# A change to a kernel

A Trainium2 kernel in raw Bass. Each change is traced through the code before it is run; then its result is given, and at the end why.

## The inputs

From the reference program:

~~~python
D_MODEL = 1024
BATCH = 1
SEQ = 512
DEPTH = 2
N_MIXERS = 2
N_META = 16
N_S5_LAYERS = (DEPTH + N_MIXERS - 1) // N_MIXERS
N_ATTN_LAYERS = DEPTH // N_MIXERS
S5_GROUP = 16
S5_GROUPS = D_MODEL // S5_GROUP
S5_STATE = 64
DT_MIN = 1e-3
DT_MAX = 1e-1
DA_HEADS = 8
DA_HEAD_DIM = D_MODEL // DA_HEADS // 2
DA_V_DIM = 2 * DA_HEAD_DIM
ROPE_THETA = 10000.0
Q_BLOCK = 128
D_FF = 256 * ((int(8 * D_MODEL / 3) + 255) // 256)
CONV_WIDTH = 3
EPS = 1e-6
kernel_name = "hybrid_s5_diffattn_convffn"
~~~

The reference program's inputs, by name, type and shape:

~~~text
x: float32 [1, 512, 1024]
meta_tokens: float32 [16, 1024]
norm_mix_gain: float32 [2, 1024]
norm_ffn_gain: float32 [2, 1024]
s5_a_re: float32 [1, 64, 64]
s5_a_im: float32 [1, 64, 64]
s5_log_dt: float32 [1, 64]
s5_b_re: float32 [1, 64, 64, 16]
s5_b_im: float32 [1, 64, 64, 16]
s5_c_re: float32 [1, 64, 16, 64]
s5_c_im: float32 [1, 64, 16, 64]
s5_d: float32 [1, 1024]
s5_w_glu: float32 [1, 1024, 2048]
s5_b_glu: float32 [1, 2048]
attn_w_qkv: float32 [1, 1024, 3072]
attn_lambda: float32 [1, 4, 64]
attn_subln_gain: float32 [1, 128]
attn_w_o: float32 [1, 1024, 1024]
ffn_w_up: float32 [2, 1024, 5632]
ffn_conv_w: float32 [2, 3, 5632]
ffn_conv_b: float32 [2, 5632]
ffn_w_down: float32 [2, 2816, 1024]
final_norm_gain: float32 [1024]
~~~

## The kernel

This version passes the check below. Parts that the changes do not touch are left out, as marked.

~~~python
import math
from contextlib import ExitStack
import numpy as np
import concourse.bass as bass
from concourse import mybir
F32 = mybir.dt.float32
F32R = mybir.dt.float32r
ACT = mybir.ActivationFunctionType
ALU = mybir.AluOpType
AX = mybir.AxisListType
P = 128
D = 1024
CT = D // P
META = 16
SEQ = 512
L = META + SEQ
# ... lines 17 to 19 left out
G, NST, GC = 64, 64, 16
T = 8
NK = L // T
BG = P // GC
HEADS, HD = 8, 64
LAMBDA_INIT = 0.8 - 0.6 * math.exp(-0.3 * 1)
CONV_W, CONV_B, GAIN_MIX, GAIN_FFN, B_GLU, SUBLN = 0, 264, 352, 368, 384, 400
PV_COLS = 401
U_GLU, U_UP0, U_DN0, U_QKV, U_WO, U_UP1, U_DN1, U_END = 0, 16, 60, 84, 108, 116, 160, 184
ALL = ((0, 264), (264, 264))
FROM12 = ((12, 258), (270, 258))
FROM16 = ((16, 256), (272, 256))
# ... lines 32 to 38 stand in the diff
TWO_PI = 2.0 * math.pi
PI_A = 6.28125
PI_B = float(np.float32(round((TWO_PI - PI_A) * 2 ** 21) / 2 ** 21))
PI_C = float(np.float32(TWO_PI - PI_A - PI_B))
PI_MAX = 3.1415925
FREE = 1
def shape_constants():
    eye = np.eye(P, dtype=np.float32)
    swap64 = np.roll(eye, 64, axis=0)
    swap32 = np.zeros((P, P), np.float32)
    for p in range(P):
# ... lines 50 to 62 stand in the diff
    def __call__(self, ins):
        ins.then_inc(self.sem, 1)
        self.k += 1
        self.eng.wait_ge(self.sem, self.base + self.k)
    def enter(self, i, steps):
        self.start, self.steps = self.base + self.k, steps
        self.base, self.k = i * steps + self.start, 0
    def leave(self, rounds):
        assert self.k == self.steps, (self.k, self.steps)
        self.base, self.k = self.start + rounds * self.steps, 0
def build(nc, inp, out):
    ds = bass.ds
    consts = nc.inline_tensor(shape_constants(), name="shape_constants").ap()
    ctx = ExitStack()
    with ctx:
        def sem(name):
            return ctx.enter_context(nc.semaphore(name))
        top = [0]
        def at(name, shape, dt, offset=None):
# ... lines 82 to 90 left out
        O_ACTH = top[0]
# ... lines 92 to 95 left out
        wH = at("wH", [P, 4, 8, P], F32R)
        O_WL = top[0]
        wL = at("wL", [P, 4, 8, P], F32R)
        O_WH = O_WL - 4096
        cst = at("cst", [P, 514], F32)
        PV = at("PV", [P, PV_COLS], F32)
        O_SCR = top[0]
        ones = at("ones", [P, P], F32)
        rstd = at("rstd", [P, L], F32)
# ... lines 105 to 110 left out
        tiny = at("tiny", [P, 640], F32)
# ... lines 112 to 114 left out
        qk = at("qk", [P, 4, L], F32, offset=O_ACTH)
        qk0 = at("qk0", [P, 2 * HEADS, META], F32, offset=O_ACTH + 4 * L)
        O_VTOK = O_ACTH + 4 * L + 2 * HEADS * META
        vtok = at("vtok", [P, NT, D], F32, offset=O_VTOK)
        O_OT = O_VTOK + NT * D
        oH = at("oH", [P, CT, L], F32R, offset=O_OT)
        oL = at("oL", [P, CT, L], F32R, offset=O_OT + CT * L)
        o_att = [O_OT + 2 * CT * L]
        def att(name, shape, dt=F32):
            t = at(name, shape, dt, offset=o_att[0])
            words = int(np.prod(shape[1:])) * mybir.dt.size(dt) // 4
            o_att[0] += -(-words // 8) * 8
            assert o_att[0] <= O_ACTL + FT * L
            return t
# ... lines 129 to 143 stand in the diff
        ytok = at("ytok", [P, SEQ // P, D], F32, offset=O_HG)
        ysq = at("ysq", [P, P], F32, offset=O_HG + 4 * D)
        END = (229344 - WORDS0) // 4
        assert top[0] <= END, (top[0], END)
        ident, swap64, swap32, mask = (cst[:, i * P:(i + 1) * P] for i in range(4))
        sgn, nsgn = cst[:, 512:513], cst[:, 513:514]
        ps = ctx.enter_context(nc.psum_tensor("ps", [P, 8, 512], F32))
        def pspan(slot, spans):
            return ps[:, 2 * slot:2 * slot + 2, 0:spans[0][1]]
        def span(ap, spans):
            t0, w = spans[0]
            return ap[:, t0:t0 + 2 * w].rearrange("p (a b) -> p a b", a=2)
        ps_row = ps[:, :, :].rearrange("p b t -> p (b t)")
        def score_base(i):
# ... lines 158 to 179 stand in the diff
        w_used = sem("w_used")
        glu_w = inp["s5_w_glu"]
        qkv_w, wo_w = inp["attn_w_qkv"], inp["attn_w_o"]
        up_w, down_w = inp["ffn_w_up"], inp["ffn_w_down"]
        def cols(mat, c0, r0=0, nk=8):
            return mat[r0:r0 + nk * P, ds(c0, P)].rearrange("(k p) c -> p k c", p=P)
        def load_unit(sp, n, src, slot, nk=8):
            if not isinstance(n, int) or n >= 2:
                sp.wait_ge(w_lo, n - 1)
            sp.dma_start(raw[:, slot % 2, 0:nk, :], src).then_inc(raw_in[slot % 2], 16)
        def split_hi(act, n, slot, half, nk=8):
            act.wait_ge(raw_in[slot % 2], half * 16 + 16)
            if not isinstance(n, int) or n >= 4:
                act.wait_ge(w_used, n - 3)
            nc.scalar.activation(wH[:, slot, 0:nk], raw[:, slot % 2, 0:nk], ACT.Copy).then_inc(w_hi, 1)
        def split_lo(pool, n, slot, nk=8):
            pool.wait_ge(w_hi, n + 1)
            nc.gpsimd.tensor_tensor(wL[:, slot, 0:nk], raw[:, slot % 2, 0:nk], wH[:, slot, 0:nk].bitcast(F32),
                                    ALU.subtract).then_inc(w_lo, 1)
        def unit_products(pe, n, slot, bank, xH, xL, spans, kt0, nk, first, last, ready=None):
            pe.wait_ge(w_hi, n + 1)
            pe.wait_ge(w_lo, n + 1)
            for k in range(nk):
                kt = kt0 + k
                if ready is not None:
                    ready(kt)
                for w, x, s0, s1 in ((wH, xH, True, False), (wH, xL, False, False), (wL, xH, False, True)):
                    for b, (t0, tw) in enumerate(spans):
                        mm = nc.tensor.matmul(ps[:, bank + b, 0:tw], w[:, slot, k, :], x[:, kt, t0:t0 + tw],
                                              start=first and k == 0 and s0,
                                              stop=last and k == nk - 1 and s1)
            mm.then_inc(w_used, 1)
        O = [O_HG]
        def s5(name, shape, dt=F32):
# ... lines 214 to 264 left out
        an = s5("an", [G, 2, 2, NST])
# ... lines 266 to 272 left out
        eps_col = tiny[:, 0:1]
        nlam = tiny[:, 1:2]
        lam_s = tiny[:, 2:4]
# ... lines 276 to 286 stand in the diff
        lam = tiny[:, 128:384]
        s_const = sem("s_const")
        s_x2 = sem("s_x2")
# ... lines 290 to 328 left out
        h_new = [sem(f"h_new{i}") for i in range(4)]
# ... lines 330 to 360 left out
        rope_ps = sem("rope_ps")
        qk_set = sem("qk_set")
        v_norm = sem("v_norm")
        v_turned = sem("v_turned")
        v_set = sem("v_set")
# ... lines 366 to 372 stand in the diff
        probs_set = sem("probs_set")
        diff_set = sem("diff_set")
        pt_ps = sem("pt_ps")
        at_set = sem("at_set")
        o_ps = sem("o_ps")
        o_set = sem("o_set")
        o_sq = sem("o_sq")
        sub_root = sem("sub_root")
        on_set = sem("on_set")
        ot_ps = sem("ot_ps")
        o_hi = sem("o_hi")
        o_lo = sem("o_lo")
# ... lines 385 to 398 left out
        def normed_x(V, b, par):
            V.tensor_tensor(xn[:, :], xb[:, par].rearrange("k j (g c) -> k g j c", c=GC),
                            ssq[:, 0].unsqueeze(1).unsqueeze(3).broadcast_to([NK, BG, T, GC]), ALU.mult).then_inc(xn_set, 1)
        def input_powers(V, link, F, b, t):
            over = lambda x: x[:, ds(b * BG, BG)].unsqueeze(2).broadcast_to([P, BG, T, GC])
# ... lines 404 to 408 left out
            V.tensor_tensor(F[:, :], F[:, :], t, ALU.add).then_inc(f_set, 1)
        block = ctx.enter_context(nc.Block())
        def ffn_loads(sp, l):
# ... lines 412 to 415 left out
            with sp.Fori(0, 2) as i:
                for c in range(12):
                    kc, nk = c % 3, (8, 8, 6)[c % 3]
# ... lines 419 to 421 left out
        def _(sp):
            sp.dma_start(cst[:, :], consts[:, 0:514]).then_inc(s_const, 16)
            sp.wait_ge(s_an, 96)
            sp.wait_ge(s_bn, 32)
            sp.wait_ge(s_cn, 32)
            sp.wait_ge(s_dt, 16)
            sp.dma_start(X2[0:2], inp["meta_tokens"].rearrange("(k j) d -> k j d", j=T)).then_inc(s_x2, 16)
            sp.dma_start(X2[2:NK], inp["x"][0].rearrange("(k j) d -> k j d", j=T)).then_inc(s_x2, 16)
# ... lines 430 to 436 left out
            def toeplitz(b, par):
                sp.wait_ge(kp_set, b + 1)
# ... lines 439 to 444 left out
            def load_next(b, par):
                sp.wait_ge(xt_ps, b - 1)
                sp.wait_ge(xn_set, b - 1)
# ... lines 448 to 457 left out
            for n in range(2, 16):
                load_unit(sp, n, cols(glu_w[0], (n % 2) * D + (n // 2) * P), n)
            ffn_loads(sp, 0)
# ... lines 461 to 466 stand in the diff
            ffn_loads(sp, 1)
            for t in range(SEQ // P):
                sp.wait_ge(y_out, t + 1)
                sp.dma_start(out[0][t * P:(t + 1) * P, :], ytok[:, t]).then_inc(out_done, 16)
            sp.wait_ge(out_done, 16 * (SEQ // P))
        @block.tensor
        def _(pe):
# ... lines 474 to 602 left out
            def hg_ready(i):
                def ready(kt):
                    pe.wait_ge(hg_hi[i], kt + 1)
                    pe.wait_ge(hg_lo[i], kt + 1)
# ... lines 607 to 616 left out
            def ffn(l, spans, spans_down):
# ... lines 618 to 636 left out
                with pe.Fori(0, 2) as i:
                    for m in range(4):
                        pe.wait_ge(h_new[1 + 2 * l], (i * 4 + (m - 1) if m else i * 3) + FREE)
                        for kc in range(3):
                            def ready(kt):
                                pe.wait_ge(act_hi[l], kt + 1)
                                pe.wait_ge(act_lo[l], kt + 1)
                            nk = (8, 8, 6)[kc]
# ... lines 645 to 650 left out
            def y_transposes(ct, n, m):
                pe.wait_ge(h_new[3], n + FREE)
# ... lines 653 to 659 left out
            def unit_part(n, k0, k1):
                if k0 == 0:
                    pe.wait_ge(w_hi, U_QKV + n + 1)
                    pe.wait_ge(w_lo, U_QKV + n + 1)
                    if n < 2:
                        pe.wait_ge(h_new[1], CT - 1 + n + FREE)
                    elif n > 2:
                        old = n - 3 if n < 5 else n - 2
                        if old % 3 < 2:
                            pe.wait_ge(rope_ps, 2 * (old // 3) + old % 3 + 1)
                        else:
                            pe.wait_ge(v_set, old // 3 + 1 + FREE)
                for k in range(k0, k1):
# ... lines 673 to 675 left out
                    for w, x, s0, s1 in ((wH, hgH, True, False), (wH, hgL, False, False), (wL, hgH, False, True)):
                        for b, (t0, tw) in enumerate(ALL):
                            mm = nc.tensor.matmul(ps[:, unit_bank(n) + b, 0:tw], w[:, n % 4, k, :], x[:, k, t0:t0 + tw],
                                                  start=k == 0 and s0, stop=k == 7 and s1)
                if k1 == 8:
                    mm.then_inc(w_used, 1)
            def v_transposes(h):
                pe.wait_ge(v_norm, h + 1 + FREE)
                bank = unit_bank(3 * h + 2)
# ... lines 685 to 711 stand in the diff
                    mm = masked(1)
                else:
                    piece(0, 0, 400, True)
                    piece(1, 384, nk, False)
                    piece(0, 400, nk, False)
# ... lines 717 to 721 left out
            def turn_head(h):
                pe.wait_ge(on_set, h + 1)
                pe.wait_ge(o_lo, h + FREE)
                if h >= HEADS - 2:
# ... lines 726 to 760 stand in the diff
                    pe.wait_ge(o_set, n)
# ... lines 762 to 768 stand in the diff
                if n + 2 < NS:
# ... lines 770 to 777 stand in the diff
                    unit_part(v_next, 0, 3)
                elif i == 2 and more:
# ... lines 780 to 795 stand in the diff
                elif i == 1 and more:
                    unit_part(v_next, 3, 5)
                elif i == 2 and more:
                    unit_part(v_next, 7, 8)
                    if more_q:
                        unit_part(q_next, 0, 1)
                elif i == 3 and more:
# ... lines 803 to 812 stand in the diff
                unit_part(1, 0, 8)
                unit_part(2, 0, 8)
                unit_part(3, 0, 4)
                v_transposes(0)
                pe.wait_ge(mask_set, 1)
                scores(0)
                unit_part(3, 4, 6)
# ... lines 820 to 839 stand in the diff
            qkv_attention()
            out_projection()
            ffn(1, FROM12, FROM16)
        @block.scalar
        def _(act):
            for s in (v_set, y_sqs):
# ... lines 846 to 849 left out
            act.dma_start(gd[:, 0:T], inp["norm_mix_gain"][0].rearrange("(g c) -> g c", c=GC).unsqueeze(1)
                          .broadcast_to([G, T, GC])).then_inc(s_an, 16)
            act.dma_start(gd[:, T], inp["s5_d"][0].rearrange("(g c) -> g c", c=GC)).then_inc(s_an, 16)
            act.dma_start(sm[:, 0], inp["s5_log_dt"].broadcast_to([P, G])).then_inc(s_dt, 16)
            act.dma_start(Bn[:, 0], inp["s5_b_re"][0].rearrange("g n c -> g (n c)")).then_inc(s_bn, 16)
            act.dma_start(Bn[:, 1], inp["s5_b_im"][0].rearrange("g n c -> g (n c)")).then_inc(s_bn, 16)
            for c, name in enumerate(("s5_c_re", "s5_c_im")):
                act.dma_start(Cn[:, :, c], inp[name][0].rearrange("(t g) c n -> (g c) t n", t=CT)).then_inc(s_cn, 16)
            act.dma_start(lam, inp["attn_lambda"][0].rearrange("a b -> (a b)").unsqueeze(0)
                          .broadcast_to([P, 4 * HD])).then_inc(lam_in, 16)
            cw = inp["ffn_conv_w"].rearrange("l j (t p) -> (l j t) p", p=P)
            rows = lambda a: a.rearrange("l (t p) -> (l t) p", p=P)
            for t, r0, src in ((0, 0, cw[0:P]), (1, 0, cw[P:2 * P]), (2, 0, cw[2 * P:264]),
# ... lines 863 to 865 left out
                act.dma_start(vstage[r0:r0 + src.shape[0], t], src).then_inc(s_vec, 16)
            act.wait_ge(ones_set, 1)
            act.wait_ge(s_dt, 16)
            nc.scalar.activation(sm[:, 1], sm[:, 0], ACT.Exp).then_inc(pro_act_dt, 1)
# ... lines 870 to 900 left out
            for j in range(T):
                nc.scalar.activation(junk[0:NK], X2[:, j], ACT.Square,
                                     accum_out=ssq[:, 0, j:j + 1]).then_inc(act_seq, 1)
# ... lines 904 to 968 left out
            def round_hg(i, ct, gain, new):
                act.wait_ge(h_new[new[0]], new[1] + FREE)
                nc.scalar.activation(hgH[:, ds(ct, 1)], hT[:, ds(ct, 1)], ACT.Copy,
                                     scale=PV[:, ds(gain, 1)]).then_inc(hg_hi[i], 1)
            def glu():
# ... lines 974 to 976 left out
                with act.Fori(0, 4) as i:
                    for q in range(2):
# ... lines 979 to 983 left out
                        nc.scalar.activation(span(cg, ALL), gate, ACT.Sigmoid,
                                             bias=PV[:, ds(i * 2 + (B_GLU + 8 + q), 1)]).then_inc(glu_sig, 1)
                        round_hg(0, i * 2 + q, i * 2 + (GAIN_FFN + q), (0, i * 2 + (q + 1)))
            def root(i):
                act.wait_ge(stat_ps[i], 1)
                nc.scalar.activation(span(sqt, ALL), ps[:, STAT[i]:STAT[i] + 2, 0:264], ACT.Sqrt, bias=eps_col,
                                     scale=1.0 / D).then_inc(stat_sqrt[i], 1)
            def ffn(l, spans, t0):
# ... lines 992 to 1009 left out
                else:
                    act.wait_ge(w_used, nd)
# ... lines 1012 to 1017 left out
                    act.wait_ge(y_set, CT + 1 + FREE)
                    nc.scalar.activation(yrt, ytot, ACT.Sqrt, bias=eps_col, scale=1.0 / D).then_inc(y_root, 1)
            def out_squares(n):
                act.wait_ge(y_set, n + 1 + FREE)
                for t in range(SEQ // P):
                    if n + t:
                        act.wait_ge(y_sqs, 4 * n + t + FREE)
                    ins = nc.scalar.activation(ysq[:, :], ps[:, n % 2, t * P:(t + 1) * P], ACT.Square,
                                               accum_out=ysum[:, 4 * n + t:4 * n + t + 1])
                    ins.then_inc(y_sqs, 1)
            def rope_swap(n):
                r = 2 * (n // 3) + n % 3
                act.wait_ge(w_used, U_QKV + n + 1)
                if r >= 2:
                    act.wait_ge(qk_set, r + FREE)
                turned_half = rope_at[r % 2][1]
                for q in range(4):
                    p = 32 * (q ^ 1)
                    ins = nc.scalar.activation(span(turned_half[32 * q:32 * q + 32], ALL),
                                               ps[p:p + 32, unit_bank(n):unit_bank(n) + 2, 0:264], ACT.Copy,
                                               scale=1.0 if n % 3 else -SCALE)
                ins.then_inc(rope_sw, 1)
            def split_next(n):
                split_hi(act, U_QKV + n + 4, n % 4, (U_QKV + n + 4) // 2)
            def v_out(h):
                act.wait_ge(v_turned, h + 1 + FREE)
                b = unit_bank(3 * h + 2)
                o = slice(h * P, (h + 1) * P)
# ... lines 1046 to 1098 stand in the diff
                nc.scalar.activation(identB[:, :], ident, ACT.Copy)
                nc.scalar.activation(maskB[:, :], mask, ACT.Copy).then_inc(mask_set, 1)
                rope_swap(0)
                split_next(0)
                rope_swap(1)
                split_next(1)
                split_next(2)
                v_out(0)
# ... lines 1107 to 1113 stand in the diff
                head_out(HEADS - 1)
            def out_projection():
                with act.Fori(0, 2) as i:
                    for m in range(4):
                        split_hi(act, i * 4 + (U_WO + 4 + m), m, i * 2 + (U_WO // 2 + 2 + m // 2))
# ... lines 1119 to 1122 left out
            nc.scalar.activation(lam_e, lam_s, ACT.Exp).then_inc(lam_exp, 1)
# ... lines 1124 to 1127 left out
        def _(dve):
# ... lines 1129 to 1243 left out
            def kernel_diagonal(b):
                dve.wait_ge(k_copied, b + 1)
                k0 = Kp[:, :, 7 * GC:8 * GC]
# ... lines 1247 to 1330 left out
            def ffn(l, spans, spans_down, t0):
# ... lines 1332 to 1372 left out
                else:
                    with dve.Fori(0, 2) as i:
                        link.enter(i, 0)
                        for m in range(4):
                            n = i * 4 + m
                            dve.wait_ge(w_used, i * 12 + (nd + 3 * m + 3))
# ... lines 1379 to 1383 left out
                            V.tensor_tensor((cg, cv)[m % 2][:, 0:SEQ].rearrange("p (a b) -> p a b", a=2), h,
                                            pspan(2 + m % 2, spans_down), ALU.add).then_inc(h_new[3], 1)
# ... lines 1386 to 1389 left out
                    dve.wait_ge(y_sqs, 4 * CT + FREE)
                    V.tensor_reduce(ytot, ysum.rearrange("p (n t) -> p t n", t=4), AX.X, ALU.add).then_inc(y_set, 1)
                    dve.wait_ge(y_root, 1)
                    link(V.reciprocal(yinv, yrt))
                    dve.wait_ge(y_set, CT + 1 + FREE)
# ... lines 1395 to 1403 left out
            def rope(n):
                h, j = n // 3, n % 3
                dve.wait_ge(rope_sw, 2 * h + j + 1)
                V.scalar_tensor_tensor(span(rope_at[j][0], ALL), pspan(unit_bank(n) // 2, ALL), 1.0 if j else -SCALE,
                                       span(cs[:, 0], ALL), ALU.mult, ALU.mult).then_inc(rope_ps, 1)
# ... lines 1409 to 1422 stand in the diff
                link(V.reciprocal(inv[:, i], esum))
                link(V.tensor_scalar(ratio, esum[:, 0:1], inv[:, i, 1:2], nlam, ALU.mult, ALU.mult))
# ... lines 1425 to 1511 stand in the diff
                link(V.reciprocal(rstd[:, :], sqt[:, :]))
                V.tensor_tensor(cs[:, :], cs[:, :], rstd[:, :].unsqueeze(1).broadcast_to([P, 2, L]),
                                ALU.mult).then_inc(qk_set, 1)
                dve.wait_ge(qk_set, 1 + FREE)
                dve.wait_ge(lam_exp, 1)
                link(V.tensor_tensor(nlam, lam_e[:, 1:2], lam_e[:, 0:1], ALU.subtract))
                link(V.tensor_scalar(nlam, nlam, LAMBDA_INIT, None, ALU.subtract))
                link(V.tensor_scalar(sub_gain, PV[:, SUBLN:SUBLN + 1], 1.0 - LAMBDA_INIT, None, ALU.mult))
                rope(0)
                rope(1)
                norm_v(0)
                maxima(0)
# ... lines 1524 to 1530 stand in the diff
                with dve.Fori(0, 2) as i:
                    for m in range(4):
                        n = i * 4 + m
# ... lines 1534 to 1540 stand in the diff
                h = span(hT[:, ds(ct, 1)].rearrange("p a t -> p (a t)"), spans)
                V.tensor_tensor(h, h, pspan(2 + m % 2, spans), ALU.add).then_inc(h_new[1 + 2 * l], 1)
            glu()
            ffn(0, ALL, ALL, 0)
# ... lines 1545 to 1548 left out
            V.tensor_reduce(lam_s, t, AX.X, ALU.add).then_inc(lam_sum, 1)
# ... lines 1550 to 1553 left out
        def _(pool):
# ... lines 1555 to 1654 left out
            def rope(n):
                h, j = n // 3, n % 3
                straight, turned_half = rope_at[j]
                pool.wait_ge(rope_ps, 2 * h + j + 1)
                link(V.tensor_tensor(turned_half, turned_half, cs[:, 1], ALU.mult))
                V.tensor_tensor(qk[:, 2 * j + h % 2], straight, turned_half, ALU.add)
                V.tensor_tensor(qk0[:, j * HEADS + h], straight[:, 0:META], turned_half[:, 0:META],
                                ALU.add).then_inc(qk_set, 1)
# ... lines 1663 to 1668 stand in the diff
                        rope(n)
                    split_lo(pool, U_QKV + 4 + n, n % 4)
                    if n and n % 3 == 0:
# ... lines 1672 to 1698 left out
~~~

## The check

Each version is built for the chip and then run in the instruction-level simulator with its race detector on. The run must end, and the outputs must be finite and agree with the reference within bounds. A version can fail by a data race, a semaphore race, a deadlock, NaN or inf, wrong values, a read of memory that it has not written, or a refusal by the build. The simulator fills memory that was never written with NaN and refuses most reads of bytes that still belong to an earlier tile.

## Change 1, to the kernel above

~~~diff
--- before.py
+++ after.py
@@ -32,7 +32,18 @@
 TILES = ((0, META),) + tuple((META + P * i, P) for i in range(SEQ // P))
 NT = len(TILES)
 NQ = NT - 1
-NS = HEADS * NQ
+NS = HEADS * NQ + 1
+FIRST_STEP = (HEADS - 1) * NQ
+def step_of(h, i):
+    return h * NQ + i + (h == HEADS - 1)
+def place_of(s):
+    if s == FIRST_STEP:
+        return HEADS - 1, NQ
+    return (s // NQ, s % NQ) if s < FIRST_STEP else (HEADS - 1, s - 1 - FIRST_STEP)
+def n_keys(i):
+    return P if i == NQ else sum(TILES[i + 1])
+def n_tiles(i):
+    return 1 if i == NQ else i + 2
 SCALE = HD ** -0.5
 WORDS0 = 16512
 MAGIC = 1.5 * 2.0 ** 23
@@ -50,13 +61,14 @@
         swap32[p ^ 32, p] = 1.0
     q, k = np.arange(P)[:, None], np.arange(P)[None, :]
     mask = np.where(k <= q, 0.0, 2.0 ** 100).astype(np.float32)
+    first_mask = np.where((k <= q) & (k // META == q // META), 0.0, 2.0 ** 100).astype(np.float32)
     sign = np.where(np.arange(P) < 64, 1.0, -1.0).astype(np.float32)[:, None]
     half = HD // 2
     inv = (10000.0 ** (-np.arange(half, dtype=np.float32) / np.float32(half))).astype(np.float32)
     ang = (np.arange(L, dtype=np.float32)[None, :] * inv[:, None]).astype(np.float32)
     cos = np.tile(np.cos(ang), (4, 1)).astype(np.float32)
     sin = np.tile(np.concatenate([-np.sin(ang), np.sin(ang)]), (2, 1)).astype(np.float32)
-    return np.concatenate([eye, swap64, swap32, mask, sign, -sign, cos, sin], axis=1)
+    return np.concatenate([eye, swap64, swap32, mask, sign, -sign, cos, sin, first_mask], axis=1)
 class Chain:
     def __init__(self, eng, sem):
         self.eng, self.sem, self.base, self.k = eng, sem, 0, 0
@@ -129,15 +141,12 @@
         Pb = att("Pb", [P, 2, L])
         Ab = att("Ab", [P, L])
         AT = att("AT", [P, NT, P])
-        Ob = att("Ob", [P, 2, NQ, P])
-        On = att("On", [P, NQ, P])
-        S0 = att("S0", [META, 2, HEADS, META])
-        P0 = att("P0", [META, 2, HEADS, META])
-        A0 = att("A0", [META, HEADS, META])
-        AT0 = att("AT0", [META, HEADS, META])
-        O0 = att("O0", [META, HEADS, P])
-        ON0 = att("ON0", [META, HEADS, P])
-        f0 = att("f0", [META, 128])
+        Ob = att("Ob", [P, 2, NQ + 1, P])
+        On = att("On", [P, NQ + 1, P])
+        v0T = att("v0T", [P, HEADS, META])
+        V0 = att("V0", [P, P])
+        mask0 = att("mask0", [P, P])
+        mask0B = att("mask0B", [P, P], mybir.dt.bfloat16)
         identB = att("identB", [P, P], mybir.dt.bfloat16)
         maskB = att("maskB", [P, P], mybir.dt.bfloat16)
         osq = att("osq", [P, P])
@@ -158,22 +167,24 @@
             return (112, 640) if i == NQ - 1 else (0, 512)
         def score_row(i, c):
             b = score_base(i)[c]
-            return ps_row[:, b:b + sum(TILES[i + 1])]
+            return ps_row[:, b:b + n_keys(i)]
         def score_rows(i):
             b0, b1 = score_base(i)
-            return ps_row[:, b0:2 * b1 - b0].rearrange("p (c k) -> p c k", c=2)[:, :, 0:sum(TILES[i + 1])]
+            return ps_row[:, b0:2 * b1 - b0].rearrange("p (c k) -> p c k", c=2)[:, :, 0:n_keys(i)]
         def probs_at(i):
             b = 2 * 512 + 384 if i == NQ - 1 else 3 * 512
-            return ps_row[:, b:b + (i + 2) * P]
+            return ps_row[:, b:b + n_tiles(i) * P]
         def out_at(i):
-            return ps[:, 3, 384:512] if i < 2 else ps[:, 2, 0:P]
+            return ps[:, 3, 384:512] if i < 2 or i == NQ else ps[:, 2, 0:P]
         def turned(h):
-            return ps[:, 2 if h < HEADS - 2 else h - (HEADS - 2)]
+            return ps[:, 2 if h < HEADS - 2 else (0, 3)[h - (HEADS - 2)]]
         vt = u[:, 0, 2:2 + L]
         def unit_bank(n):
             return 2 if n == 2 else 4 + 2 * ((n + (n > 2)) % 2)
         rope_at = (cv[:, :], cg[:, :]), (sqt[:, :], u[:, 1, 2:2 + L])
-        first_row = ps[:, 5, 0:HEADS * META].rearrange("p (h q) -> p h q", q=META)
+        first_row = ps[:, 1, 0:P].rearrange("p (h q) -> p h q", q=META)
+        def wo_bank(n):
+            return (6, 4, 0, 2)[n % 4]
         raw_in = [sem(f"raw_in{i}") for i in range(2)]
         w_hi = sem("w_hi")
         w_lo = sem("w_lo")
@@ -276,11 +287,8 @@
         lam_e = tiny[:, 4:6]
         mn, esum = tiny[:, 8:10], tiny[:, 12:14]
         ratio = tiny[:, 14:15]
-        inv = tiny[:, 16:24].rearrange("p (i c) -> p i c", c=2)
-        hsq, hrt, hinv = (tiny[:, 32:36], tiny[:, 24:28]), tiny[:, 40:44], tiny[:, 48:52]
-        by_c = lambda t: t.rearrange("p (c h) -> p c h", c=2)
-        mn0, sum0, inv0 = by_c(f0[:, 0:16]), by_c(f0[:, 16:32]), by_c(f0[:, 32:48])
-        ratio0, sq0, rt0, rinv0 = (f0[:, k:k + 8] for k in (48, 56, 64, 72))
+        inv = tiny[:, 16:26].rearrange("p (i c) -> p i c", c=2)
+        hsq, hrt, hinv = (tiny[:, 32:37], tiny[:, 58:63]), tiny[:, 40:45], tiny[:, 48:53]
         sub_gain = tiny[:, 56:57]
         ysum = tiny[:, 64:96]
         ytot, yrt, yinv = tiny[:, 96:100], tiny[:, 100:104], tiny[:, 104:108]
@@ -366,7 +374,7 @@
         v_zero = sem("v_zero")
         mask_set = sem("mask_set")
         head_in = sem("head_in")
-        first = sem("first")
+        mask0_in = sem("mask0_in")
         sc_ps = sem("sc_ps")
         row_ps = sem("row_ps")
         max_set = sem("max_set")
@@ -461,6 +469,9 @@
             sp.dma_start(cs[:, :].rearrange("p a t -> p (a t)"), consts[:, 514:514 + 2 * L]).then_inc(cs_in, 16)
             for n in range(3 * HEADS):
                 load_unit(sp, U_QKV + n, cols(qkv_w[0], (n % 3) * D + (n // 3) * P), n % 4)
+                if n == 4:
+                    sp.wait_ge(w_used, U_QKV)
+                    sp.dma_start(mask0[:, :], consts[:, 514 + 2 * L:514 + 2 * L + P]).then_inc(mask0_in, 16)
             with sp.Fori(0, 2) as i:
                 for c in range(4):
                     load_unit(sp, i * 4 + (U_WO + c), cols(wo_w[0], i * (4 * P) + c * P), c)
@@ -685,27 +696,34 @@
                 for t, (t0, tn) in enumerate(TILES):
                     o = ps[0:tn, bank + 1, 0:P] if t == 0 else ps[:, bank, (t - 1) * P:t * P]
                     mm = nc.tensor.transpose(o, vt[:, t0:t0 + tn], ident)
+                if h == HEADS - 1:
+                    mm = nc.tensor.transpose(ps[:, bank + 1, P:2 * P], v0T[:, :].rearrange("p h q -> p (h q)"), ident)
                 mm.then_inc(v_turned, 1)
             def scores(n):
-                h, i = n // NQ, n % NQ
-                q0, nq = TILES[i + 1]
-                nk = q0 + nq
+                h, i = place_of(n)
+                nk = n_keys(i)
+                q0 = 0 if i == NQ else TILES[i + 1][0]
                 if n:
                     pe.wait_ge(probs_set, n)
-                if i == 0:
+                if i == 0 or i == NQ:
                     pe.wait_ge(qk_set, 2 * h + 3 + FREE)
                 if i == NQ - 1 and h >= 2:
                     pe.wait_ge(o_lo, h - 1 + FREE)
-                q, k = qk[:, h % 2], qk[:, 2 + h % 2]
+                if i == NQ:
+                    pe.wait_ge(mask_set, 2)
+                    by_row = qk0[:, :].rearrange("p n q -> p (n q)")
+                    q, k = by_row[:, 0:P], by_row[:, P:2 * P]
+                else:
+                    q, k = qk[:, h % 2], qk[:, 2 + h % 2]
                 half = [slice(HD * c, HD * c + HD) for c in range(2)]
                 base = score_base(i)
                 def piece(c, a, b, stop):
                     return nc.tensor.matmul(ps_row[:, base[c] + a:base[c] + b], q[half[c], q0:nk], k[half[c], a:b],
                                             start=True, stop=stop)
                 def masked(c):
-                    return nc.tensor.matmul(ps_row[:, base[c] + q0:base[c] + nk], identB[:, :], maskB[:, :],
+                    return nc.tensor.matmul(ps_row[:, base[c] + q0:base[c] + nk], identB[:, :], (mask0B if i == NQ else maskB)[:, :],
                                             start=False, stop=True)
-                if i < NQ - 1:
+                if i != NQ - 1:
                     piece(0, 0, nk, False)
                     piece(1, 0, nk, False)
                     masked(0)
@@ -726,35 +744,11 @@
                     pe.wait_ge(probs_set, NS)
                 for t in range(NQ):
                     mm = nc.tensor.transpose(turned(h)[:, t * P:(t + 1) * P], On[:, t], ident)
+                if h == HEADS - 2:
+                    mm = nc.tensor.transpose(ps[:, 1, 0:P], On[:, NQ], ident)
                 mm.then_inc(ot_ps, 1)
-            def first_scores():
-                pe.wait_ge(qk_set, 2 * HEADS + 1 + FREE)
-                for h in range(HEADS):
-                    for c in range(2):
-                        half = slice(HD * c, HD * c + HD)
-                        o = ps[0:META, 6 + c, h * META:(h + 1) * META]
-                        nc.tensor.matmul(o, qk0[half, h], qk0[half, HEADS + h], start=True, stop=False)
-                        mm = nc.tensor.matmul(o, identB[:, 0:META], maskB[:, 0:META], start=False, stop=True)
-                mm.then_inc(first, 1)
-            def first_turned():
-                pe.wait_ge(first, 4)
-                for h in range(HEADS):
-                    mm = nc.tensor.transpose(ps[0:META, 7, h * META:(h + 1) * META], A0[:, h],
-                                             ident[0:META, 0:META])
-                mm.then_inc(first, 1)
-            def first_output():
-                pe.wait_ge(first, 6)
-                for h in range(HEADS):
-                    mm = nc.tensor.matmul(ps[0:META, 4 + h // 4, (h % 4) * P:(h % 4 + 1) * P], AT0[:, h],
-                                          vtok[0:META, 0, h * P:(h + 1) * P], start=True, stop=True)
-                mm.then_inc(first, 1)
-            def first_back():
-                pe.wait_ge(first, 10)
-                for h in range(HEADS):
-                    mm = nc.tensor.transpose(ps[:, 5, h * META:(h + 1) * META], ON0[:, h], ident[0:META, 0:META])
-                mm.then_inc(first, 1)
-            def attend(h, i):
-                n = h * NQ + i
+            def attend(n):
+                h, i = place_of(n)
                 q_next, k_next, v_next = 3 * (h + 2), 3 * (h + 1) + 1, 3 * (h + 1) + 2
                 more, more_q = h + 1 < HEADS, h + 2 < HEADS
                 if n:
@@ -762,7 +756,7 @@
                 else:
                     pe.wait_ge(v_set, 1 + FREE)
                 pe.wait_ge(diff_set, n + 1)
-                for t in range(i + 2):
+                for t in range(n_tiles(i)):
                     k0 = TILES[t][0]
                     mm = nc.tensor.transpose(probs_at(i)[:, t * P:(t + 1) * P], Ab[:, k0:k0 + P], ident)
                 mm.then_inc(pt_ps, 1)
@@ -770,8 +764,9 @@
                     scores(n + 2)
                 if i == 0 and h >= 2:
                     turn_head(h - 2)
-                if n == NS - 2:
+                if n == NS - 1:
                     turn_head(HEADS - 2)
+                wo_parts(n, 0)
                 if i == 0 and more:
                     unit_part(k_next, 0, 4)
                 elif i == 1 and more:
@@ -780,16 +775,12 @@
                     unit_part(v_next, 5, 7)
                 elif i == 3 and more_q:
                     unit_part(q_next, 1, 5)
-                if n == NS - NQ:
-                    first_turned()
-                if n == NS - NQ + 2:
-                    first_back()
-                if i == 0:
+                if i == 0 or i == NQ:
                     pe.wait_ge(v_set, h + 1 + FREE)
                 pe.wait_ge(at_set, n + 1)
-                for t in range(i + 2):
-                    mm = nc.tensor.matmul(out_at(i), AT[:, t, :], vtok[:, t, h * P:(h + 1) * P],
-                                          start=t == 0, stop=t == i + 1)
+                for t in range(n_tiles(i)):
+                    values = V0[:, :] if i == NQ else vtok[:, t, h * P:(h + 1) * P]
+                    mm = nc.tensor.matmul(out_at(i), AT[:, t, :], values, start=t == 0, stop=t == n_tiles(i) - 1)
                 mm.then_inc(o_ps, 1)
                 if i == 0 and more:
                     unit_part(k_next, 4, 8)
@@ -803,10 +794,35 @@
                     v_transposes(h + 1)
                     if more_q:
                         unit_part(q_next, 5, 8)
-                if n == NS - NQ - 2:
-                    first_scores()
-                if n == NS - NQ:
-                    first_output()
+                wo_parts(n, 1)
+            parts = {(FIRST_STEP - 1, 0): (0, 0, 2), (FIRST_STEP - 1, 1): (0, 2, 3),
+                     (FIRST_STEP, 0): (0, 3, 4), (FIRST_STEP, 1): (0, 4, 5),
+                     (FIRST_STEP + 1, 0): (1, 0, 2), (FIRST_STEP + 1, 1): (1, 2, 3),
+                     (FIRST_STEP + 2, 0): (1, 3, 5), (FIRST_STEP + 2, 1): (0, 5, 6),
+                     (FIRST_STEP + 3, 0): (1, 5, 6)}
+            def wo_parts(n, late):
+                if (n, late) not in parts:
+                    return
+                unit, k0, k1 = parts[n, late]
+                if k0 == 0:
+                    pe.wait_ge(w_hi, U_WO + unit + 1)
+                    pe.wait_ge(w_lo, U_WO + unit + 1)
+                    if unit == 0:
+                        pe.wait_ge(rope_ps, 2 * (HEADS - 1) + 2)
+                    else:
+                        pe.wait_ge(v_set, HEADS + FREE)
+                wo_products(unit, range(k0, k1), ALL, start=k0 == 0)
+            def wo_products(unit, kts, spans, start=False, stop=False):
+                for kt in kts:
+                    pe.wait_ge(o_hi, kt + 1)
+                    pe.wait_ge(o_lo, kt + 1 + FREE)
+                    for w, x, s0, s1 in ((wH, oH, True, False), (wH, oL, False, False), (wL, oH, False, True)):
+                        for b, (t0, tw) in enumerate(spans):
+                            mm = nc.tensor.matmul(ps[:, wo_bank(unit) + b, 0:tw], w[:, unit % 4, kt, :],
+                                                  x[:, kt, t0:t0 + tw],
+                                                  start=start and kt == kts[0] and s0,
+                                                  stop=stop and kt == kts[-1] and s1)
+                return mm
             def qkv_attention():
                 unit_part(0, 0, 8)
                 stat_products(1)
@@ -820,20 +836,28 @@
                 scores(1)
                 unit_part(3, 6, 8)
                 for n in range(NS):
-                    attend(n // NQ, n % NQ)
+                    attend(n)
             def out_projection():
-                def ready(kt):
-                    if kt == 0:
-                        pe.wait_ge(first, 13)
-                    if kt == HEADS - 1:
-                        turn_head(HEADS - 1)
-                    pe.wait_ge(o_hi, kt + 1)
-                    pe.wait_ge(o_lo, kt + 1 + FREE)
-                for n in range(CT):
-                    if n >= 4:
+                last = HEADS - 1
+                pe.wait_ge(o_lo, last + FREE)
+                pe.wait_ge(w_hi, U_WO + 3)
+                pe.wait_ge(w_lo, U_WO + 3)
+                wo_products(2, range(5), ALL, start=True)
+                turn_head(last)
+                wo_products(2, range(5, last), ALL)
+                for n in range(2):
+                    wo_products(n, (last - 1,), ALL)
+                    wo_products(n, range(last - 1), ((0, META),))
+                for n in range(3):
+                    wo_products(n, (last,), ALL, stop=True).then_inc(w_used, 1)
+                for n in range(3, CT):
+                    pe.wait_ge(w_hi, U_WO + n + 1)
+                    pe.wait_ge(w_lo, U_WO + n + 1)
+                    if n == 3:
+                        pe.wait_ge(o_set, NS)
+                    else:
                         pe.wait_ge(h_new[2], n - 3 + FREE)
-                    unit_products(pe, U_WO + n, n % 4, 2 * ((n + 2) % 4), oH, oL, ALL, 0, 8, True, True,
-                                  ready if n == 0 else None)
+                    wo_products(n, range(HEADS), ALL, start=True, stop=True).then_inc(w_used, 1)
                 pe.wait_ge(h_new[2], CT - 2 + FREE)
             glu()
             ffn(0, ALL, ALL)
@@ -1046,53 +1070,58 @@
                 if h == 0:
                     act.wait_ge(v_zero, 1)
                 nc.scalar.activation(vtok[:, 1:NT, o], ps[:, b].rearrange("p (t c) -> p t c", c=P), ACT.Copy)
-                nc.scalar.activation(vtok[0:META, 0:1, o], ps[0:META, b + 1:b + 2, 0:P], ACT.Copy).then_inc(v_set, 1)
+                ins = nc.scalar.activation(vtok[0:META, 0:1, o], ps[0:META, b + 1:b + 2, 0:P], ACT.Copy)
+                if h == HEADS - 1:
+                    ins = nc.scalar.activation(V0[:, :], ps[:, b + 1, P:2 * P], ACT.Copy)
+                ins.then_inc(v_set, 1)
             def exponentials(n):
-                i = n % NQ
+                i = place_of(n)[1]
                 act.wait_ge(max_set, n + 1)
-                nk = sum(TILES[i + 1])
+                nk = n_keys(i)
                 for c in range(2):
                     ins = nc.scalar.activation(Pb[:, c, 0:nk], score_row(i, c), ACT.Exp, bias=mn[:, c:c + 1],
                                                scale=-1.0, accum_out=esum[:, c:c + 1])
                 ins.then_inc(probs_set, 1)
-            def attend(h, i):
-                n = h * NQ + i
+            def attend(n):
+                h, i = place_of(n)
                 more = h + 1 < HEADS
+                if n == 2 * NQ:
+                    act.wait_ge(mask0_in, 16)
+                    nc.scalar.activation(mask0B[:, :], mask0[:, :], ACT.Copy).then_inc(mask_set, 1)
                 if i < 2 and more:
                     rope_swap(3 * (h + 1) + i)
                     split_next(3 * (h + 1) + i)
                 if n + 2 < NS:
                     exponentials(n + 2)
-                if n == NS - NQ - 1:
-                    act.wait_ge(first, 2)
-                    nc.scalar.activation(P0[:, :], S0[:, :], ACT.Exp, scale=-1.0).then_inc(first, 1)
-                if n == NS - NQ + 1:
-                    act.wait_ge(first, 8)
-                    nc.scalar.activation(rt0, sq0, ACT.Sqrt, bias=eps_col[0:META], scale=1.0 / P).then_inc(first, 1)
-                if n == NS - NQ + 2:
-                    act.wait_ge(first, 11)
-                    nc.scalar.activation(oH[:, :, 0:META], first_row, ACT.Copy, scale=sub_gain).then_inc(first, 1)
+                if n == NS - 3:
+                    head_root(HEADS - 2)
+                if n == NS - 1:
+                    head_out(HEADS - 2)
                 act.wait_ge(o_set, n + 1)
                 if n:
                     act.wait_ge(o_sq, n)
-                nc.scalar.activation(osq[:, :], Ob[:, h % 2, i], ACT.Square,
-                                     accum_out=hsq[h % 2][:, i:i + 1]).then_inc(o_sq, 1)
+                par = 0 if i == NQ else h % 2
+                nc.scalar.activation(osq[:, :], Ob[:, par, i], ACT.Square,
+                                     accum_out=hsq[par][:, i:i + 1]).then_inc(o_sq, 1)
                 if i == 0 and h >= 2:
                     head_out(h - 2)
-                if n == NS - 2:
-                    head_out(HEADS - 2)
-                if i == 0 and h:
+                if i == 0 and h and more:
                     head_root(h - 1)
                 if i == 2 and more:
                     split_next(3 * (h + 1) + 2)
                 if i == 3 and more:
                     v_out(h + 1)
             def head_root(h):
-                act.wait_ge(o_sq, (h + 1) * NQ)
-                nc.scalar.activation(hrt, hsq[h % 2], ACT.Sqrt, bias=eps_col, scale=1.0 / P).then_inc(sub_root, 1)
+                act.wait_ge(o_sq, step_of(h, NQ - 1) + 1 + (h == HEADS - 2))
+                nt = NQ + (h == HEADS - 2)
+                nc.scalar.activation(hrt[:, 0:nt], hsq[h % 2][:, 0:nt], ACT.Sqrt, bias=eps_col,
+                                     scale=1.0 / P).then_inc(sub_root, 1)
             def head_out(h):
                 act.wait_ge(ot_ps, h + 1 + FREE)
-                nc.scalar.activation(oH[:, h, META:L], turned(h), ACT.Copy, scale=sub_gain).then_inc(o_hi, 1)
+                ins = nc.scalar.activation(oH[:, h, META:L], turned(h), ACT.Copy, scale=sub_gain)
+                if h == HEADS - 2:
+                    ins = nc.scalar.activation(oH[:, :, 0:META], first_row, ACT.Copy, scale=sub_gain)
+                ins.then_inc(o_hi, 1)
             def qkv_attention():
                 root(1)
                 act.wait_ge(w_used, U_QKV)
@@ -1107,7 +1136,7 @@
                 exponentials(0)
                 exponentials(1)
                 for n in range(NS):
-                    attend(n // NQ, n % NQ)
+                    attend(n)
                 act.wait_ge(qk_set, 2 * HEADS + 1 + FREE)
                 act.dma_start(fgain[:, :], inp["final_norm_gain"].unsqueeze(0).broadcast_to([P, D])).then_inc(fgain_in, 16)
                 head_root(HEADS - 1)
@@ -1409,14 +1438,15 @@
             def norm_v(h):
                 dve.wait_ge(w_used, U_QKV + 3 * h + 3)
                 dve.wait_ge(v_turned, h + FREE)
+                V.tensor_tensor(v0T[:, h], ps[:, unit_bank(3 * h + 2), 0:META], rstd[:, 0:META], ALU.mult)
                 V.tensor_tensor(span(vt, ALL), pspan(unit_bank(3 * h + 2) // 2, ALL), span(rstd, ALL),
                                 ALU.mult).then_inc(v_norm, 1)
             def maxima(n):
                 dve.wait_ge(sc_ps, n + 1)
-                V.tensor_reduce(mn, score_rows(n % NQ), AX.X, ALU.min).then_inc(max_set, 1)
+                V.tensor_reduce(mn, score_rows(place_of(n)[1]), AX.X, ALU.min).then_inc(max_set, 1)
             def difference(n):
-                i = n % NQ
-                nk = sum(TILES[i + 1])
+                i = place_of(n)[1]
+                nk = n_keys(i)
                 dve.wait_ge(probs_set, n + 1)
                 if n:
                     dve.wait_ge(pt_ps, n)
@@ -1425,87 +1455,51 @@
                 V.scalar_tensor_tensor(Ab[:, 0:nk], Pb[:, 1, 0:nk], ratio, Pb[:, 0, 0:nk],
                                        ALU.mult, ALU.add).then_inc(diff_set, 1)
                 dve.wait_ge(diff_set, n + 1)
-            def attend(h, i):
-                n = h * NQ + i
+            def attend(n):
+                h, i = place_of(n)
+                more = h + 1 < HEADS
                 dve.wait_ge(pt_ps, n + 1)
                 if n:
                     dve.wait_ge(o_ps, n)
-                V.tensor_copy(AT[:, 0:i + 2], probs_at(i).rearrange("p (t q) -> p t q", q=P)).then_inc(at_set, 1)
+                V.tensor_copy(AT[:, 0:n_tiles(i)], probs_at(i).rearrange("p (t q) -> p t q", q=P)).then_inc(at_set, 1)
                 if n + 1 < NS:
                     difference(n + 1)
-                if i < 2 and h + 1 < HEADS:
+                if i < 2 and more:
                     rope(3 * (h + 1) + i)
-                if i == 3 and h + 1 < HEADS:
+                if i == 3 and more:
                     norm_v(h + 1)
-                if n == NS - NQ - 1:
-                    first_centred()
-                if n == NS - NQ + 1:
-                    first_squares()
                 if n + 2 < NS:
                     maxima(n + 2)
+                if n == NS - 2:
+                    head_norm(HEADS - 2)
+                if n == NS - 1:
+                    head_rest(HEADS - 2)
                 dve.wait_ge(o_ps, n + 1)
                 if n:
                     dve.wait_ge(o_sq, n)
-                V.tensor_scalar(Ob[:, h % 2, i], out_at(i), inv[:, i, 0:1], None, ALU.mult).then_inc(o_set, 1)
-                if i == 1 and h:
+                V.tensor_scalar(Ob[:, 0 if i == NQ else h % 2, i], out_at(i), inv[:, i, 0:1], None,
+                                ALU.mult).then_inc(o_set, 1)
+                if i == 1 and h and more:
                     head_norm(h - 1)
                 if i == 0 and h >= 2:
                     head_rest(h - 2)
-                if n == NS - 2:
-                    head_rest(HEADS - 2)
-                if n == NS - NQ - 1:
-                    first_difference()
-                if n == NS - NQ:
-                    first_copied()
-                if n == NS - NQ + 1:
-                    first_norm()
-                if n == NS - NQ + 2:
-                    first_rest()
             def head_norm(h):
                 dve.wait_ge(sub_root, h + 1)
-                dve.wait_ge(o_set, (h + 1) * NQ)
+                dve.wait_ge(o_set, step_of(h, NQ - 1) + 1 + (h == HEADS - 2))
                 dve.wait_ge(ot_ps, h + FREE)
-                link(V.reciprocal(hinv, hrt))
-                V.tensor_tensor(On[:, :], Ob[:, h % 2], hinv.unsqueeze(2).broadcast_to([P, NQ, P]),
+                nt = NQ + (h == HEADS - 2)
+                link(V.reciprocal(hinv[:, 0:nt], hrt[:, 0:nt]))
+                V.tensor_tensor(On[:, 0:nt], Ob[:, h % 2, 0:nt], hinv[:, 0:nt].unsqueeze(2).broadcast_to([P, nt, P]),
                                 ALU.mult).then_inc(on_set, 1)
                 dve.wait_ge(on_set, h + 1)
             def head_rest(h):
                 dve.wait_ge(o_hi, h + 1)
-                V.scalar_tensor_tensor(oL[:, h, META:L], turned(h), sub_gain, oH[:, h, META:L].bitcast(F32),
-                                       ALU.mult, ALU.subtract).then_inc(o_lo, 1)
-            def over(t, n):
-                return t.unsqueeze(len(t.shape)).broadcast_to([*t.shape, n])
-            def first_centred():
-                dve.wait_ge(first, 1)
-                s0 = ps[0:META, 6:8, 0:HEADS * META].rearrange("p c (h k) -> p c h k", k=META)
-                link(V.tensor_reduce(mn0, s0, AX.X, ALU.min))
-                V.tensor_tensor(S0[:, :], s0, over(mn0, META), ALU.subtract).then_inc(first, 1)
-            def first_difference():
-                dve.wait_ge(first, 3)
-                link(V.tensor_reduce(sum0, P0[:, :], AX.X, ALU.add))
-                link(V.reciprocal(inv0, sum0))
-                link(V.tensor_tensor(ratio0, sum0[:, 0], inv0[:, 1], ALU.mult))
-                link(V.tensor_scalar(ratio0, ratio0, nlam[0:META], None, ALU.mult))
-                link(V.tensor_tensor(A0[:, :], P0[:, 1], over(ratio0, META), ALU.mult))
-                V.tensor_tensor(A0[:, :], A0[:, :], P0[:, 0], ALU.add).then_inc(first, 1)
-            def first_copied():
-                dve.wait_ge(first, 5)
-                V.tensor_copy(AT0[:, :], ps[0:META, 7, 0:HEADS * META]
-                              .rearrange("p (h q) -> p h q", q=META)).then_inc(first, 1)
-            def first_squares():
-                dve.wait_ge(first, 7)
-                o = ps[0:META, 4:6].rearrange("p a (h c) -> p (a h) c", c=P)
-                link(V.tensor_tensor(O0[:, :], o, over(inv0[:, 0], P), ALU.mult))
-                link(V.tensor_tensor(ON0[:, :], O0[:, :], O0[:, :], ALU.mult))
-                V.tensor_reduce(sq0, ON0[:, :], AX.X, ALU.add).then_inc(first, 1)
-            def first_norm():
-                dve.wait_ge(first, 9)
-                link(V.reciprocal(rinv0, rt0))
-                V.tensor_tensor(ON0[:, :], O0[:, :], over(rinv0, P), ALU.mult).then_inc(first, 1)
-            def first_rest():
-                dve.wait_ge(first, 12)
-                V.scalar_tensor_tensor(oL[:, :, 0:META], first_row, sub_gain, oH[:, :, 0:META].bitcast(F32),
-                                       ALU.mult, ALU.subtract).then_inc(first, 1)
+                ins = V.scalar_tensor_tensor(oL[:, h, META:L], turned(h), sub_gain, oH[:, h, META:L].bitcast(F32),
+                                             ALU.mult, ALU.subtract)
+                if h == HEADS - 2:
+                    ins = V.scalar_tensor_tensor(oL[:, :, 0:META], first_row, sub_gain, oH[:, :, 0:META].bitcast(F32),
+                                                 ALU.mult, ALU.subtract)
+                ins.then_inc(o_lo, 1)
             def qkv_attention():
                 dve.wait_ge(stat_sqrt[1], 1)
                 dve.wait_ge(cs_in, 16)
@@ -1524,7 +1518,7 @@
                 difference(0)
                 maxima(1)
                 for n in range(NS):
-                    attend(n // NQ, n % NQ)
+                    attend(n)
                 head_norm(HEADS - 1)
                 head_rest(HEADS - 1)
             def out_projection():
@@ -1534,7 +1528,7 @@
                         dve.wait_ge(w_used, n + (U_WO + 1))
                         V.tensor_tensor(span(hT[:, ds(n, 1)].rearrange("p a t -> p (a t)"), ALL),
                                         span(hT[:, ds(n, 1)].rearrange("p a t -> p (a t)"), ALL),
-                                        pspan((m + 2) % 4, ALL), ALU.add).then_inc(h_new[2], 1)
+                                        pspan(wo_bank(m) // 2, ALL), ALU.add).then_inc(h_new[2], 1)
                         split_gain(2, n, i * 4 + (GAIN_FFN + 8 + m), n + 1)
             def add_down(l, ct, used, m, spans):
                 dve.wait_ge(w_used, used)
@@ -1663,6 +1657,8 @@
             def qkv():
                 clear_sum(1)
                 pool.wait_ge(w_used, U_QKV)
+                V.memset(oH[:, :, 0:META], 0.0)
+                V.memset(oL[:, :, 0:META], 0.0)
                 V.memset(vtok[:, 0], 0.0).then_inc(v_zero, 1)
                 for n in range(3 * HEADS):
                     if n == 0 or n % 3 == 1:
~~~

### Trace

1. Hunks in order.
   - Header: `NS` 32 to 33, `FIRST_STEP` 28, `step_of`, `place_of`, `n_keys`, `n_tiles`.
   - Constants: `first_mask` appended.
   - Buffers: `Ob`, `On` get a fifth tile; `v0T`, `V0`, `mask0`, `mask0B` replace `S0`…`f0`.
   - PSUM: `probs_at`, `out_at`, `turned`, `first_row` (bank 1), `wo_bank`.
   - `tiny`: `inv`, `hsq`, `hrt`, `hinv` widened, the second `hsq` moved. Semaphore `first` becomes `mask0_in`.
   - SP: mask load at `n == 4`.
   - PE: extra V transpose, `scores`, `turn_head`, `attend(n)`, `wo_parts`, `out_projection`.
   - ACT: `V0` copy, mask cast, `head_root`, `head_out` moved.
   - DVE: `v0T` write, `attend(n)`, `head_norm`, `head_rest` moved; `add_down`'s neighbour uses `wo_bank`.
   - Pool: two memsets of the `oH`, `oL` first columns.

2. Numbering. Steps 0 to 27 map to `(s // 4, s % 4)`, 28 to (7, 4), 29 to 32 to (7, 0..3). `step_of(7, 3)` is 32 and `step_of(6, 3)` is 27. `head_root(6)` waits `o_sq >= 29`, which includes step 28. Consistent.

3. Space and `tiny`. Removed words: 256+256+128+128+1024+1024+128 = 2944. Added: 256+128+128+128+128+64 = 832. The region shrinks. `inv` 16:26, `hsq` 32:37 and 58:63, `hrt` 40:45, `hinv` 48:53 and `sub_gain` 56 do not overlap, and `ysum` starts at 64.

4. Is `mask0B` written before `scores(28)` reads it? SP waits `w_used >= 84`, loads `mask0`, and increments `mask0_in` to 16; ACT casts at step 8 and raises `mask_set` to 2; PE has `pe.wait_ge(mask_set, 2)`. The constant columns 514+2L to 514+2L+128 exist. Closed by that wait.

5. Step 28 operands. `qk0` flattened gives 256 columns, queries 0:128 and keys 128:256, matching `qk0[:, j * HEADS + h]`. The wait `2*7+3+1 = 18` is the full count. `V0` is written by ACT before `v_set`, and PE waits `v_set >= 9` at `i == NQ`. `v0T[:, h]` is written by DVE before `v_norm`. All 128 columns are filled by eight heads before the last `v_transposes`.

6. Early projection. Unit 0 uses banks 6 and 7; K unit 22 has `unit_bank` 6, guarded by `rope_ps >= 16`. Unit 1 uses banks 4 and 5; V unit 23 has bank 4, guarded by `v_set >= 9`. The needed `o_hi`/`o_lo` counts (kt 4 at step 28, kt 5 at step 30) come from steps 24 and 29. First columns are zeros by the Pool memsets, and the true values are added later by `((0, META),)`. The real write in `head_out(6)` follows `ot_ps`, which follows these PE reads. Those accesses are ordered.

7. Score banks near the end. `score_base(3)` is `(112, 640)`, with rows of 528: the c=1 row spans 640 to 1168, so it includes bank 2 columns 0:144. `scores(32)` is issued in PE step 30, after `o_lo >= 7` releases bank 2 from `turned(5)`. Who next writes bank 2? Step 31 has `i = 2`, so `out_at(2)` is `ps[:, 2, 0:P]`: the same bank and columns as the row still to be read by `exponentials(32)`.

8. What orders this in a middle trip? Take head 3, step 14 (`i = 2`): PE runs `scores(16)`, whose `pe.wait_ge(probs_set, 16)` shows that step 15's exponentials, the wide row, have finished. Only then does it write `out_at(2)`. So the protection is the wait inside `scores(n + 2)`.

9. Last trip, step 31. `if n + 2 < NS` is 33 < 33, false, so there is no `scores` and no wait. Formerly the step with `i = 2` in the last head was 30 = old `NS - 2`, where `turn_head(HEADS - 2)` ran `pe.wait_ge(probs_set, NS)` before the output matmul. The change moves that call to `n == NS - 1`, step 32, one step later.

10. Does another PE wait in step 31 imply `probs_set >= 33`? The waits are:
    - `o_set >= 31`: DVE step 30 did `difference(31)` (needs `probs_set >= 32`), `maxima(32)`, then waits `o_ps >= 31`, `o_sq >= 30`, and writes `Ob`. `o_sq` 30 is ACT's square of step 29, issued before `exponentials(32)` in ACT step 30. Not covered.
    - `diff_set >= 32`: needs `probs_set >= 32` only.
    - `wo_parts(31, 0)` is `(1, 5, 6)`: `o_hi >= 6`, `o_lo >= 7`, both from step 29.
    - `at_set >= 32`: DVE step 31 waits `pt_ps >= 32` and `o_ps >= 31`, then copies. `difference(32)`, which would wait `probs_set >= 33`, comes after this copy.
    
    None reaches `exponentials(32)`. That ACT instruction pair waits only `max_set >= 33`, raised in DVE step 30, and then runs independently of PE step 31.

11. Could `head_norm(6)` add the order? DVE waits `sub_root >= 7`, which ACT raises after `exponentials(32)`, but the call sits after the `at_set` increment in DVE step 31, so PE does not wait for it. The suspicion stands: the step 31 matmul writes bank 2 columns 0:128 with `start=True` while ACT may still read columns 0:144 for `Exp`. The Trainium skill's PSUM page requires two engines on one bank and quadrant to be kept apart by semaphores, reads against writes included.

12. Remaining places.
    - Step 32: `turn_head(6)` writes banks 0 and 1 after `probs_set >= 33`, and its `on_set` 7 comes from DVE step 31 without a cycle.
    - `turned(7)` is bank 3, free after AT of step 32. Unit 3 takes banks 2 and 3 after `o_set >= 33` and `o_lo >= 9`.
    - Units 4 onward wait `h_new[2]`.
    
    No cycle appears.

13. Weighing. Mask, numbering, space and early projection hold. The one fault is the lost `probs_set` wait at step 31, an unordered ACT read against a PE write of bank 2. The missing order is certain from the printed lines; whether the values would also be spoiled depends on timing. The forecast is that the race detector reports it.

Verdict before the run: it fails with a data race (chance of passing: 7 in 100).

### Result

The version was refused by the build.

~~~text
AssertionError: memset: ap has dtype dt.float32r, which MEMSET cannot write (the compiler back end fails NEFF generation with NCC_IXCG864, an ISA check); memset a float32 bitcast of the access pattern instead, ap.bitcast(dt.float32), which fills it with the constant's float32 bits (a float32r matmul truncates the low 12 mantissa bits of whatever the tile holds)
  line 1692, in kernel: build(nc, aps, out)
  line 1547, in build: @block.gpsimd
  line 1678, in _: qkv()
  line 1660, in qkv: V.memset(oH[:, :, 0:META], 0.0)
~~~

## Trying a fix

The build stops at `V.memset(oH[:, :, 0:META], 0.0)`, called from `qkv()`: MEMSET cannot write float32r. Change 1 added that line and its twin on `oL`, and both tensors are declared `F32R`. The twin comes second, so the build never reached it. `vtok` is `F32` and is not affected. A repair can write zero through a float32 view; `.bitcast(F32)`, already used on `oH` in `head_rest`, keeps the tensors as the matmuls need them.

The build refusal hid the race of trace steps 9 to 11: at step 31 PE writes bank 2 with no wait for `exponentials(32)`. Since `turn_head(HEADS - 2)` moved to step 32, PE step 31 needs its own wait for `probs_set` at `NS`.

~~~diff
--- before.py
+++ after.py
@@ -767,4 +767,6 @@
                 if n == NS - 1:
                     turn_head(HEADS - 2)
+                if n == NS - 2:
+                    pe.wait_ge(probs_set, NS)
                 wo_parts(n, 0)
                 if i == 0 and more:
@@ -1658,6 +1660,6 @@
                 clear_sum(1)
                 pool.wait_ge(w_used, U_QKV)
-                V.memset(oH[:, :, 0:META], 0.0)
-                V.memset(oL[:, :, 0:META], 0.0)
+                V.memset(oH[:, :, 0:META].bitcast(F32), 0.0)
+                V.memset(oL[:, :, 0:META].bitcast(F32), 0.0)
                 V.memset(vtok[:, 0], 0.0).then_inc(v_zero, 1)
                 for n in range(3 * HEADS):
~~~

Both memsets now write float32 zeros, whose bits are also zero as float32r. The added wait orders step 31's output matmul after ACT's reads of bank 2. It cannot close a cycle: `exponentials(32)` needs only `maxima(32)` in DVE step 30, which needs scores that PE issued in its step 30. No count or space changes. The remaining risk is a second fault in left-out lines or in the early projection, which has not yet run. Chance of passing: 80 in 100.

The patched version passed the check.

The run confirms that the patched version builds and passes the check; it was not run on a chip. The memset casts cure the refusal. No run tested the added wait alone. It stands ahead of `wo_parts(31, 0)`, whose products go to banks 4 and 5 and do not need it, so it gives up their overlap with `exponentials(32)`. Just before the output matmul would also do.

## Why change 1 failed

The rule comes from the builder's message: the dtype of the access pattern decides whether MEMSET may write it, and slicing a float32r tensor keeps its dtype. Before the change the printed lines show no memset of these columns: `nc.scalar.activation(oH[:, :, 0:META], first_row, ...)` and a DVE `scalar_tensor_tensor` wrote them. Through the float32 view the same bytes receive zeros, and the truncation that the message mentions cannot change a zero.

On a chip. The build refuses this version, so no program exists and nothing reaches a chip.

The trace in hindsight. No step checked the memset's operand. Step 1 listed "Pool: two memsets of the `oH`, `oL` first columns", and step 6 used them as given: "First columns are zeros by the Pool memsets". That is false of this version, since the build refuses the first of them. The printed `F32R` in both declarations, set against the `F32` of `vtok` on the next memset line, would have raised the question; the rule itself is the builder's.

Step 6 also did not trace the order from the memsets to PE. The printed chain is `v_zero`, raised by the `vtok` memset that follows the two on Pool, to ACT's `v_out(0)`, then in ACT's order to `head_out`, whose `o_hi` PE waits for.

Steps 7 to 11 hold on the point that decides: none of the listed waits reaches `probs_set` 33. The patched version adds this wait, but no run showed the race, since the build stopped first. Step 13's "The one fault" was too narrow, and its "early projection hold" was false, since the build refused the memsets on which the early projection rests. The forecast of a race report was wrong in kind, because no step considered a build refusal of these memsets.

To carry over. When a change adds a memset, look up the dtype of the access pattern that it writes, which is the tile's declared dtype unless a bitcast changes it: by the builder's message a float32r access pattern is refused, and a float32 bitcast is the form that it offers. Do this before ranking run-time races, since a build refusal comes first.
